# A change to a kernel

A Trainium2 kernel in raw Bass. Each change is traced through the code before it is run; then its result is given, and at the end why.

## The inputs

From the reference program:

~~~python
D_MODEL = 1024
BATCH = 1
SEQ = 512
DEPTH = 2
HEAD_DIM = 64
N_TOK_HEADS = 12
N_KV_HEADS = 3
GQA_GROUP = N_TOK_HEADS // N_KV_HEADS
N_MEM_HEADS = 4
N_MEM = 256
Q_W = N_TOK_HEADS * HEAD_DIM
KV_W = N_KV_HEADS * HEAD_DIM
QM_W = N_MEM_HEADS * HEAD_DIM
IN_W = Q_W + 2 * KV_W + QM_W
MIX_WIDTH = Q_W + QM_W
D_FF = -(-8 * D_MODEL // (3 * 256)) * 256
N_MIXERS = 3
BLOCK = 128
A_RADIUS = 128
C_GROUPS = ((128, 1), (512, 4), (2048, 16))
ROPE_THETA = 500000.0
ROPE_DIMS = HEAD_DIM // 4
AXIAL_THETA = 10000.0
GRID_W = 64
EPS = 1e-6
N_A = (DEPTH + 2) // N_MIXERS
N_B = (DEPTH + 1) // N_MIXERS
ATTN_SCALE = HEAD_DIM ** -0.5
DEPTH_2 = 1
RW_HEADS = 8
RW_HEAD_DIM = 64
RW_DIM = RW_HEADS * RW_HEAD_DIM
W_LORA = 64
A_LORA = 64
G_LORA = 128
GN_EPS = 64e-5
MLA_HEADS = 8
QK_NOPE = 64
QK_ROPE = 32
V_HEAD = 64
Q_LORA = 384
KV_LORA = 256
ROPE_THETA_2 = 10000.0
Q_BLOCK = 128
N_GROUPS = 4
EXPERTS_PER_GROUP = 8
N_EXPERTS = N_GROUPS * EXPERTS_PER_GROUP
TOP_K = 2
D_EXPERT = 256
def setup_inputs(seed=0):
    out = dict(first_inputs(seed))
    for name, value in second_inputs(seed + 1).items():
        if name != "x":
            out[name + "_2"] = value
    return out
def setup_inputs(seed=0):
    import zlib
    import numpy as np
    out = dict(_drawn_inputs(seed))
    spreads = {}
    factors = {'mem_norm_g': 2.865,
     'attn_sink': 8.0,
     'qk_norm_g': 7.762,
     'g_ffn_post': 2.87,
     'mix_norm_g_2': 5.446,
     'rw_w_up_2': 27.824,
     'rw_a0_2': 5.454,
     'rw_k_k_2': 24.824,
     'rw_k_a_2': 3.383,
     'rw_gn_w_2': 46.59,
     'rw_gn_b_2': 55.077,
     'mla_g_qa_2': 8.0,
     'mla_g_kva_2': 7.623,
     'ffn_norm_g_2': 14.521,
     'moe_b_group_2': 38.606,
     'moe_b_router_2': 44.701,
     'final_norm_g_2': 7.788}
    for name, (base, spread) in spreads.items():
        noise = np.random.default_rng([zlib.crc32(name.encode()), seed]).standard_normal(out[name].shape)
        drawn = base * np.exp(spread * noise) if base else spread * noise
        out[name] = __import__('jax').numpy.asarray(drawn.astype(out[name].dtype))
    for name, factor in factors.items():
        out[name] = (out[name] * factor).astype(out[name].dtype)
    return out
~~~

## The kernel

This version passes the check below. Parts that the changes do not touch are left out, as marked.

~~~python
from contextlib import ExitStack, nullcontext
import numpy as np
import concourse.bass as bass
from concourse import mybir
F32 = mybir.dt.float32
I32 = mybir.dt.int32
F32R = mybir.dt.float32r
U32 = mybir.dt.uint32
ALU = mybir.AluOpType
ACT = mybir.ActivationFunctionType
AX = mybir.AxisListType.X
P = 128
NT = 4
S = 512
# ... lines 15 to 22 left out
def const_table():
    parts, at = [], [0]
    def put(name, a):
# ... lines 26 to 29 left out
        CONST[name] = (at[0], at[0] + a.shape[1])
        at[0] += a.shape[1]
# ... lines 32 to 49 left out
    up = lambda n: (sc // (2 * n) == tc // (2 * n)) & (sc % (2 * n) < n) & (tc % (2 * n) >= n)
# ... lines 51 to 85 left out
    last = None
class Mark:
    counting = True
    def __init__(self, sem, by, step=1):
        self.sem, self.by, self.step, self.n, self.at = sem, by, step, 0, {}
    def up(self, *name):
        self.n += self.step
        self.at[name] = self.n
        self.by.last = (self.sem, self.n)
        return self.sem, self.step
    def __getitem__(self, name):
        name = name if isinstance(name, tuple) else (name,)
        return self.sem, (self.at.get(name, self.step) if Mark.counting else self.at[name])
def build(nc, I, out, hn_scr, y_scr, x_scr, consts):
    with ExitStack() as ctx:
# ... lines 101 to 120 left out
        X = i4(Xf)
# ... lines 122 to 157 left out
        def at(name, col, n):
# ... lines 159 to 169 left out
        def bank(e, key, by, step, of=allb):
# ... lines 171 to 179 left out
        held = lambda *key: ps[seat.get(key, 0) if Mark.counting else seat[key]]
# ... lines 181 to 261 left out
        CKf = at("CK", 2048, 1152)
        CK = i4(CKf)
        CQf = at("CQ", 3200, 1536)
        CQ = i4(CQf)
        SCf = at("SC", 4736, 1536)
        SC, SCK = i4(SCf), i4(at("SCK", 13952, 1024))
        QDT, KDT = k3(at("QDT", 6272, 1536)), k3(at("KDT", 7808, 1024))
# ... lines 269 to 325 left out
        def a_split(e, hi, view, *name):
            e.wait_ge(*v_half[name])
            e.activation(view(hi[1]), view(hi[0]), ACT.Copy).then_inc(*a_half.up(*name))
# ... lines 329 to 356 left out
        def a_mkv_bank(e, l, i):
            e.wait_ge(*p_mkv["mkv", l, i])
            bk = held("mkv", l, i)
            e.activation(KM[:, i, :], bk[:, 0:256], ACT.Copy).then_inc(*a_mkv.up("km", l, i))
            e.activation(VM[:, i, :], bk[:, 256:512], ACT.Copy).then_inc(*a_mkv.up("vm", l, i))
# ... lines 362 to 380 left out
        def a_mkv_turn(e, l, i, hp):
            e.wait_ge(*p_mkv["kms", l, i, hp])
            e.activation(KMS[:, :, 2 * hp:2 * hp + 2, i * P:(i + 1) * P], held("kms", l, i, hp).rearrange(
                "p (v h q) -> p v h q", v=2, h=2), ACT.Copy).then_inc(*a_mkv.up("kms", l, i, hp))
# ... lines 385 to 547 left out
        def a_qkv_bank(e, l, i, c):
            c0, n = CHUNKS[c]
            e.wait_ge(*p_qkv["qkv", l, i, c])
            e.activation(QKV[:, i, c0:c0 + n], held("qkv", l, i, c)[:, 0:n], ACT.Copy).then_inc(*a_qkv.up("out", l, i, c))
# ... lines 552 to 555 left out
        def v_rotate(e, m, dst1, dst2, x1, x2, c, s, t1, t2, *name):
            e.wait_ge(*vec.last)
            e.tensor_tensor(t1, x1, s, ALU.mult).then_inc(*m.up(*name, 1))
# ... lines 559 to 564 left out
            e.tensor_tensor(dst2, dst2, t1, ALU.add).then_inc(*m.up(*name))
# ... lines 566 to 610 left out
        PTC = at("PTC", 24064, 2048).rearrange("p (k n) -> p k n", k=4)
# ... lines 612 to 701 left out
        def a_divisors(e, u, last):
# ... lines 703 to 705 left out
            e.activation(RDEN, held("r", u["name"])[:, 0:256], ACT.Copy).then_inc(*a_att.up("r", u["name"]))
        def turned(u, k):
            return p_att[("turned", u["name"]) if k == u["n"] // P - 1 else ("t", u["name"], k)]
        def a_turns(e, u, old):
            if old:
                e.wait_ge(*p_att["pv", old])
            for k in range(u["n"] // P):
                if not on_vec(k):
                    e.wait_ge(*turned(u, k))
                    e.activation(u["pt"][:, k, :], held("t", u["name"], k), ACT.Copy).then_inc(*a_att.up("pt", u["name"], k))
# ... lines 716 to 740 left out
        def v_out(e, u):
            e.wait_ge(*p_att["pv", u["name"]])
            e.wait_ge(*a_att["r", u["name"]])
            two = lambda ap: ap[:, 0:256].rearrange("p (m q) -> p m q", m=2)
            e.tensor_tensor(u["o"], two(held("o", u["name"])), two(RDEN), ALU.mult).then_inc(*v_att.up("o", u["name"]))
# ... lines 746 to 781 left out
        def a_prepare(e, l, g, i):
# ... lines 783 to 786 left out
            e.activation(QST[:, gb, :, i * P:(i + 1) * P], held("q", l, g, i).rearrange("p (h q) -> p h q", h=4),
                         ACT.Copy).then_inc(*a_att.up("q", l, g, i))
            if g < 3:
                e.wait_ge(*p_att["k", l, g, i])
                e.activation(KST[:, gb, :, i * P:(i + 1) * P], held("k", l, g, i)[:, 0:256].rearrange(
                    "p (v q) -> p v q", v=2), ACT.Copy).then_inc(*a_att.up("k", l, g, i))
# ... lines 793 to 937 left out
        def v_post_end(e, tag):
            v_post_step(e, tag, NT)
            v_post.at[(*tag, "end")] = v_post.n
        def a_post_step(e, tag, i):
# ... lines 942 to 947 left out
            if i and z["split"]:
                hi = z["split"][0]
                for x in ((), (), (), range(NT))[i - 1] if tag == ("dn", 1) else (i - 1,):
                    e.wait_ge(*v_half[(*tag, x)])
                    e.activation(tile_of(x)(hi[1]), tile_of(x)(hi[0]), ACT.Copy).then_inc(*a_half.up(*tag, x))
# ... lines 953 to 1020 left out
        def a_o_high(e, l, i):
            e.wait_ge(*v_half["O", l, i])
            e.activation(tile_of(i)(T16r), tile_of(i)(T16f), ACT.Copy).then_inc(*a_half.up("O", l, i))
        def a_wo(e, l):
# ... lines 1025 to 1028 left out
            for k in range(4):
                e.wait_ge(*v_half["W", l, k])
                e.activation(WOH[l][k][1], WOH[l][k][0], ACT.Copy).then_inc(*a_half.up("W", l, k))
# ... lines 1032 to 1051 left out
        def p_gate_bank(e, l, c, q, j, ts=slice(0, 512)):
            wv = halves(GUJ(l, c))
            by = (v_gu, ("t1" if j == 0 else "t2", l, c, q))
# ... lines 1055 to 1060 left out
        def p_gate_up(e, l):
# ... lines 1062 to 1064 left out
            first = [(q, j) for q in range(2) for j in range(2)]
            for q, j in first:
                if (q, j) == first[-1]:
# ... lines 1068 to 1070 left out
            for q, j in first:
                p_gate_bank(e, l, 0, q, j, slice(256, 512))
            slot_done[GUJ(l, 0)] = (p_gu, (l, 0, 1, 1))
            for c in range(1, 11):
                e.wait_ge(*a_half["w", GUJ(l, c), 3072])
                for q, j in first:
                    p_gate_bank(e, l, c, q, j)
                slot_done[GUJ(l, c)] = (p_gu, (l, c, 1, 1))
        def v_gate_up(e, l):
            for c in range(11):
                for q in range(2):
# ... lines 1082 to 1084 left out
                    e.scalar_tensor_tensor(TMPG[q], TMPG[q], 1.0, held("gu", l, c, q, 0), ALU.add, ALU.mult).then_inc(
                        *v_gu.up("t1", l, c, q))
# ... lines 1087 to 1197 left out
        Z = k3(at("Z", 0, 7168))
# ... lines 1199 to 1218 left out
        def p_columns(e):
            first = p_rows(e, 0)
# ... lines 1221 to 1225 left out
            for s4, (c0, nc_) in enumerate(ZC):
# ... lines 1227 to 1236 left out
                for c in range(c0, c0 + nc_):
                    p_column_part(e, c, range(8))
                    if s4 >= 2:
                        for _ in range(s4 - 1):
                            next(first, None)
                slot_done[ZJ[s4]] = (p_z, ("z", c0 + nc_ - 1))
            for _ in first:
                pass
        def v_columns(e):
            first = v_rows(e, 0)
            for t, s, b in ((w0h, "rw_w0_2", None), (a0h, "rw_a0_2", None), (oka, "rw_k_a_2", 1.0)):
                e.tensor_scalar(t, gcol(s)[:, 0:4], 0.5 if b is None else -1.0, b, ALU.mult, *(() if b is None else (ALU.add,))
                                ).then_inc(*v_z.up("column", s))
            e.wait_ge(*d_xio["out"])
            for b_ in range(2):
                e.memset(ZI[:, b_, 0:1], 0.0).then_inc(*v_z.up("zero", b_))
            mu = gcol("rw_mu_2")
            for s4, (c0, nc_) in enumerate(ZC):
                for q in range(nc_):
                    if q == ZTAKE[s4]:
                        v_take(e, ZJ[s4 + 1], 4096)
                    c = c0 + q
                    zi, zc = ZI[:, c % 2, :], Z[:, c, :]
                    e.wait_ge(*a_z["zi", c])
                    e.tensor_tensor(zc, zi[:, 0:512], zi[:, 1:513], ALU.subtract).then_inc(*v_z.up("step", c))
                    e.wait_ge(*vec.last)
                    e.scalar_tensor_tensor(zc, zc, mu[:, c:c + 1], zi[:, 1:513], ALU.mult, ALU.add).then_inc(*v_z.up("z", c))
                    if s4 >= 2:
                        for _ in range(s4 - 1):
                            next(first, None)
                if s4 == 0:
                    e.wait_ge(*a_z["tanh", 13])
                    e.tensor_scalar(Z[:, 13, :], Z[:, 13, :], 0.5, 0.5, ALU.mult, ALU.add).then_inc(*v_z.up("g"))
            for _ in first:
                pass
        def a_columns(e):
            first = a_rows(e, 0)
            seen = 0
            for s4, (c0, nc_) in enumerate(ZC):
                for q in range(nc_):
                    if q == ZTAKE[s4]:
                        a_take(e, ZJ[s4 + 1], 4096)
                    c = c0 + q
                    e.wait_ge(*p_z["z", c])
                    if seen < 2:
                        e.wait_ge(*v_z["zero", 1])
                    else:
                        e.wait_ge(*v_z["z", before_c[c]])
                    seen += 1
                    e.activation(ZI[:, c % 2, 1:513], held("z", c), ACT.Copy).then_inc(*a_z.up("zi", c))
                    if s4 >= 2:
                        for _ in range(s4 - 1):
                            next(first, None)
                if s4 == 0:
                    e.wait_ge(*v_z["z", 13])
                    e.activation(Z[0:64, 12, :], Z[0:64, 12, :], ACT.Tanh).then_inc(*a_z.up("tanh", 12))
                    e.activation(Z[:, 13, :], Z[:, 13, :], ACT.Tanh, scale=0.5).then_inc(*a_z.up("tanh", 13))
            for _ in first:
                pass
        zorder = [c0 + q for c0, nc_ in ZC for q in range(nc_)]
        before_c = {c: [d for d in zorder[:x] if d % 2 == c % 2][-1] for x, c in enumerate(zorder) if x >= 2}
        p_rw, v_rw, a_rw, g_rw = [mark(n, o) for n, o in (
            ("rw_bank", pe), ("rw_step", vec), ("rw_moved", act), ("rw_mask", pool))]
        v4 = lambda ap: ap.rearrange("p (m n) -> p m n", m=4)
        i8 = lambda ap: ap.rearrange("p (i n) -> p i n", i=8)
        by_half = lambda ap, cc: ap.rearrange("p (m c n) -> p m c n", c=2, n=64)[:, :, cc, :]
        SETS = []
        for q, base_ in enumerate((place("SET0", 0, 2560), at("SET1", 7168, 2560))):
            SETS.append((v4(base_[:, 0:1024]), base_[:, 1024:1536], base_[:, 1536:2048], base_[:, 2048:2560], small(8)))
        y_, yc, q_ = [place(n, 2560 + 512 * q, 512) for q, n in enumerate(("yv", "yc", "yq"))]
        o_ = [9728]
        def buf(name, n):
            o_[0] += n
            return at(name, o_[0] - n, n)
        VT = [v4(buf(f"Vt{x}", 512)) for x in range(2)]
        GMS = [i8(buf(f"GM{x}", 2048)) for x in range(2)]
        Kt, Bt, Q2 = [v4(buf(n, 512)) for n in ("Kt", "Bt", "Q2")]
        XX, AU, PP = [i8(buf(n, 1024)) for n in ("XX", "AU", "PP")]
        RT = [buf(f"RT{x}", 512) for x in range(2)]
        T1b = i8(buf("T1b", 512))
        LM = [i8(buf(f"LM{x}", 512)) for x in range(2)]
        Fm, Ec, Sst = buf("Fm", 512), buf("Ec", 512), buf("Sst", 512)
        o_[0] = 24576
        T0, T1, T2, T3, T4, T5 = [buf(f"T{x}", 512) for x in range(6)]
        LOW, HIGH = slice(0, 64), slice(64, 128)
# ... lines 1322 to 1327 stand in the diff
            hh, m = it // 4, it % 4
            return m, hh, slice(64 * hh, 64 * hh + 64)
        pairs = [(m, m + 4) for m in range(4)]
        SEL = {n: k_(n).rearrange("p (h d) -> p h d", h=2)[:, :, 0] for n in ("bones", "bmean")}
        SS = [small(8) for _ in range(2)]
        over_rows = lambda ap: ap.unsqueeze(2).broadcast_to((P, 8, 64))
        by_head = lambda ap: ap.rearrange("p (i n) -> p i n", n=64)
        def p_by_token(e, name, src, sel, by, step):
            bk = bank(e, name, by, step, sideb)
            for m in range(4):
                t = mm(e, bk[:, 2 * m:2 * m + 2], src[:, m * P:(m + 1) * P], SEL[sel], True, True)
            t.then_inc(*p_rw.up(*name))
        def p_to_rows(e, name, src, by, step):
            bk = bank(e, name, by, step, sideb)
            for m in range(4):
                t = mm(e, bk[:, m * P:(m + 1) * P], src[:, m * P:(m + 1) * P], ident, True, True)
            t.then_inc(*p_rw.up(*name))
        def p_rows(e, j):
            D_ = SETS[j % 2]
            cs = slice(j * P, (j + 1) * P)
            loaded(e, MISCJ)
            e.wait_ge(*v_z["g"])
            bk = bank(e, ("w", j), a_rw, ("w", j), sideb)
            mm(e, bk, wu[:, cs], Z[0:64, 12, :], True, True).then_inc(*p_rw.up("w", j))
            bk = bank(e, ("a", j), a_rw, ("a", j), sideb)
            mm(e, bk, au[:, cs], Z[64:128, 12, :], True, True).then_inc(*p_rw.up("a", j))
            yield from (1, 2)
            e.wait_ge(*a_rw["kk2", j])
            p_by_token(e, ("ss", j), D_[3], "bones", v_rw, ("ss", j))
            yield from (3, 4, 5)
            if j == 0:
                p_unread(e, 10, sideb)
            e.wait_ge(*a_rw["kk", j])
            p_to_rows(e, ("kkb", j), RT[0], v_rw, ("kkn", j))
            yield from (6, 7, 8, 9, 10, 11)
            e.wait_ge(*v_rw["rk", j])
            bk = bank(e, ("bon", j), v_rw, ("ready", j), sideb)
            mm(e, bk, k_("bones"), T1, True, True).then_inc(*p_rw.up("bon", j))
            yield from (12, 13)
        def a_rows(e, j):
            js, BON = slice(j, j + 1), SETS[j % 2][3]
            k0_ = Z[:, 4 + j, :]
            if j:
                e.wait_ge(*v_rw["ready", j - 1])
            if j > 1:
                e.wait_ge(*v_rw["yb", j - 2])
            e.wait_ge(*v_z["z", 4 + j])
            e.activation(BON, k0_, ACT.Square, scale=gcol("rw_k_k_2")[:, js]).then_inc(*a_rw.up("kk2", j))
            e.activation(T5, k0_, ACT.Copy, scale=gcol("rw_k_k_2")[:, js]).then_inc(*a_rw.up("kk1", j))
            e.wait_ge(*p_rw["w", j])
            e.activation(T0, held("w", j), ACT.Tanh, bias=w0h[:, js], scale=0.5).then_inc(*a_rw.up("w", j))
            e.wait_ge(*p_rw["a", j])
            e.activation(T4, held("a", j), ACT.Tanh, bias=a0h[:, js], scale=0.5).then_inc(*a_rw.up("a", j))
            yield from (1, 2)
            e.wait_ge(*v_rw["scan", j])
            e.activation(T2, T1, ACT.Exp).then_inc(*a_rw.up("up", j))
            e.activation(T3, T1, ACT.Exp, scale=-1.0).then_inc(*a_rw.up("down", j))
            yield 3
            e.wait_ge(*v_rw["shift", j])
            e.activation(T0, T0, ACT.Exp).then_inc(*a_rw.up("e0", j))
            yield 4
            e.wait_ge(*v_rw["kkr", j])
            e.activation(by_head(RT[0]), over_rows(SS[0]), ACT.Sqrt).then_inc(*a_rw.up("kk", j))
            yield from (5, 6, 7)
            e.wait_ge(*v_rw["at", j])
            e.wait_ge(*v_rw["a", j])
            e.activation(T0, T4, ACT.Identity, bias=oka[:, js], scale=gcol("rw_k_a_2")[:, js]).then_inc(*a_rw.up("ka", j))
            yield from (8, 9, 10, 11, 12, 13)
        def v_rows(e, j):
            ARt, KH, BH, BON, Wc = SETS[j % 2]
            r_, k0_, v_ = Z[:, j, :], Z[:, 4 + j, :], Z[:, 8 + j, :]
            js = slice(j, j + 1)
            yield 1
            e.wait_ge(*a_rw["w", j])
            e.tensor_scalar(T0, T0, C1, C1, ALU.mult, ALU.add).then_inc(*v_rw.up("w", j))
            e.wait_ge(*vec.last)
            e.tensor_tensor_scan(T1, k_("keep"), T0, 0.0, ALU.mult, ALU.add).then_inc(*v_rw.up("scan", j))
            yield 2
            e.wait_ge(*vec.last)
            e.tensor_tensor(T0, T1, T0, ALU.subtract).then_inc(*v_rw.up("shift", j))
# ... lines 1408 to 1412 left out
            e.wait_ge(*a_rw["a", j])
            e.tensor_scalar(T4, T4, 0.5, 0.5, ALU.mult, ALU.add).then_inc(*v_rw.up("a", j))
            yield from (4, 5)
            e.wait_ge(*a_rw["up", j])
            e.tensor_tensor(ARt[:, :, 128:256], v4(T2), v4(r_), ALU.mult).then_inc(*v_rw.up("rt", j))
# ... lines 1418 to 1420 left out
            e.wait_ge(*a_rw["e0", j])
            e.wait_ge(*vec.last)
            e.scalar_tensor_tensor(ARt[:, :, 0:128], v4(T0), -1.0, v4(T5), ALU.mult, ALU.mult).then_inc(*v_rw.up("at", j))
# ... lines 1424 to 1426 left out
            e.wait_ge(*a_rw["ka", j])
# ... lines 1428 to 1443 left out
        def p_group_norm(e, j):
# ... lines 1445 to 1448 left out
            e.wait_ge(*a_rw["sq", j])
            p_by_token(e, ("var", j), q_, "bmean", v_rw, ("var", j))
            yield from (4, 5, 6)
            e.wait_ge(*a_rw["dev", j])
# ... lines 1453 to 1456 left out
        def a_group_norm(e, j):
# ... lines 1458 to 1460 left out
            e.activation(q_, yc, ACT.Square).then_inc(*a_rw.up("sq", j))
            yield from (3, 4, 5)
            e.wait_ge(*v_rw["rdev", j])
            e.activation(by_head(RT[1]), over_rows(SS[1]), ACT.Sqrt).then_inc(*a_rw.up("dev", j))
            yield from (6, 7, 8)
            e.wait_ge(*v_rw["yn", j])
            e.activation(yc, yc, ACT.Identity, bias=gcol("rw_gn_b_2")[:, js], scale=gcol("rw_gn_w_2")[:, js]).then_inc(
                *a_rw.up("yw", j))
            yield from (9, 10)
        def v_group_norm(e, j):
# ... lines 1471 to 1483 left out
            e.wait_ge(*a_rw["yw", j])
# ... lines 1485 to 1489 left out
        def p_front(e, j):
# ... lines 1491 to 1499 left out
                    for x, L in ((0, BH), (128, KH)):
                        for cc, cr in enumerate(SIDES):
                            for hh, hs in enumerate(SIDES):
                                o0 = m % 2 * 256 + x
                                t = mm(e, bks[hh][cr, o0:o0 + 128].rearrange("p (x n) -> p x n", x=2), of_chunk(L, m, cc)[hs],
                                       ARt[hs, m, :].rearrange("p (x c n) -> p x c n", x=2, c=2)[:, :, cc, :], True, True)
                t.then_inc(*p_rw.up("gm", j, mp))
                yield
            bks = [bank(e, ("low", j, hh), v_rw, ("low", j, hh), mainb) for hh in range(2)]
            for m in range(4):
                for cc, cr in enumerate(SIDES):
                    for hh, hs in enumerate(SIDES):
                        t = mm(e, bks[hh][cr, m * 64:m * 64 + 64], ARt[hs, m, 64 * cc:64 * cc + 64], of_chunk(BH, m, cc)[hs],
                               True, True)
            t.then_inc(*p_rw.up("low", j))
            for x, src in enumerate((lambda m: v_[:, m * P:(m + 1) * P], lambda m: KH[:, m * P:(m + 1) * P],
                                     lambda m: BH[:, m * P:(m + 1) * P], lambda m: ARt[:, m, 0:128])):
                bk = bank(e, ("T", j, x), a_rw, ("T", j, x), mainb)
                for m in range(4):
                    t = tr(e, bk[:, m * P:(m + 1) * P], src(m))
                t.then_inc(*p_rw.up("T", j, x))
                if x % 2:
                    yield
            bk = bank(e, ("us", j), a_rw, ("us", j), mainb)
            e.wait_ge(*v_rw["gm", j, 1, 1])
            e.wait_ge(*a_rw["T", j, 0])
            for it in range(8):
                m, hh, hs = item(it)
                for cr in SIDES:
                    t = mm(e, bk[cr, it * 64:it * 64 + 64], GM[cr, it, 128:192], Vt[cr, m, hs], True, True)
            t.then_inc(*p_rw.up("us", j))
            yield
        def a_front(e, j):
            yield
            yield
            halves_of = lambda ap: ap.rearrange("p (m h n) -> p m h n", m=4, h=2)
            for x, dst in enumerate((VT[j % 2], Kt, Bt)):
                e.wait_ge(*p_rw["T", j, x])
                e.activation(dst, v4(held("T", j, x)), ACT.Copy).then_inc(*a_rw.up("T", j, x))
                if x == 1:
                    yield
            e.wait_ge(*p_rw["T", j, 3])
            e.activation(AU.rearrange("p (h m) n -> p m h n", h=2)[:, :, :, 0:64], halves_of(held("T", j, 3)), ACT.Copy).then_inc(
                *a_rw.up("T", j, 3))
            yield
            e.wait_ge(*p_rw["us", j])
            e.activation(AU[:, :, 64:128], i8(held("us", j)), ACT.Copy).then_inc(*a_rw.up("us", j))
            yield
        def v_front(e, j):
            GM = GMS[j % 2]
            if j > 1:
                e.wait_ge(*p_rw["y", j - 2])
            for mp in range(2):
                e.wait_ge(*p_rw["gm", j, mp])
                for hh in range(2):
                    e.tensor_tensor(GM[:, 4 * hh + 2 * mp:4 * hh + 2 * mp + 2, :],
                                    held("gm", j, mp, hh).rearrange("p (i n) -> p i n", i=2),
                                    k_("mgram").unsqueeze(1).broadcast_to((P, 2, 256)), ALU.mult).then_inc(
                        *v_rw.up("gm", j, mp, hh))
                yield
            e.wait_ge(*p_rw["low", j])
            if j:
                e.wait_ge(*p_rw["pp", j - 1, 1])
            for hh in range(2):
                e.tensor_tensor(XX[:, 4 * hh:4 * hh + 4, 0:64], held("low", j, hh)[:, 0:256].rearrange("p (m n) -> p m n", m=4),
                                k_("low1").unsqueeze(1).broadcast_to((P, 4, 64)), ALU.mult).then_inc(*v_rw.up("low", j, hh))
            e.wait_ge(*v_rw["gm", j, 1, 1])
            e.tensor_tensor(XX[:, :, 64:128], GM[:, :, 0:64], k_("up1").unsqueeze(1).broadcast_to((P, 8, 64)), ALU.mult).then_inc(
                *v_rw.up("up", j))
            yield
            e.wait_ge(*vec.last)
            e.tensor_tensor(XX.rearrange("p i (x n) -> p i x n", x=2), XX.rearrange("p i (x n) -> p i x n", x=2),
                            k_("ident64").unsqueeze(1).unsqueeze(1).broadcast_to((P, 8, 2, 64)), ALU.add).then_inc(
                *v_rw.up("x0", j))
            yield
            yield
        def p_middle(e, j):
            GM, Vt = GMS[j % 2], VT[j % 2]
            if j == 0:
                p_unread(e, 8, mainb)
            for lv, n in enumerate(LEVELS):
                x = lv % 2
# ... lines 1582 to 1605 stand in the diff
                bk = bank(e, ("pp", j, q), a_rw, ("pp", j, q), mainb)
                e.wait_ge(*v_rw["x", j, 4, q])
                for r in range(4):
                    it = 4 * q + r
                    for cr in SIDES:
                        t = mm(e, bk[cr, r * P:r * P + 128], XX[cr, it, 64:128], AU[cr, it, :], True, True)
                t.then_inc(*p_rw.up("pp", j, q))
            yield
            eb_ = [bank(e, ("e", j, cc), v_rw, ("e", j, cc), mainb) for cc in range(2)]
            for two in pairs:
                for cc, cr in enumerate(SIDES):
                    for it in two:
                        m, hh, hs = item(it)
                        mm(e, eb_[cc][hs, m * 64:m * 64 + 64], Kt[cr, m, hs], Vt[cr, m, hs], m == 0, False)
            fb = [bank(e, ("f", j, cc), v_rw, ("f", j, cc), mainb) for cc in range(2)]
            e.wait_ge(*a_rw["pp", j, 1])
            for two in pairs:
                for cc, cr in enumerate(SIDES):
                    for it in two:
                        m, hh, hs = item(it)
                        t = mm(e, fb[cc][hs, m * 64:m * 64 + 64], PP[cr, it, 0:64], Bt[cr, m, hs], True, True)
            t.then_inc(*p_rw.up("f", j))
            yield
            for two in pairs:
                for cc, cr in enumerate(SIDES):
                    for it in two:
                        m, hh, hs = item(it)
                        t = mm(e, eb_[cc][hs, m * 64:m * 64 + 64], Bt[cr, m, hs], PP[cr, it, 64:128], False, True)
            t.then_inc(*p_rw.up("e", j))
            qb = [bank(e, ("q2", j, cc), v_rw, ("q2", j, cc), mainb) for cc in range(2)]
            for two in pairs:
                for cc, cr in enumerate(SIDES):
                    for it in two:
                        m, hh, hs = item(it)
                        t = mm(e, qb[cc][hs, m * 64:m * 64 + 64], PP[cr, it, 0:64], GM[cr, it, 64:128], True, True)
            t.then_inc(*p_rw.up("q2", j))
            yb = [bank(e, ("out", j, cc), v_rw, ("y", j, cc), sideb) for cc in range(2)]
            for two in pairs:
                for cc, cr in enumerate(SIDES):
                    for it in two:
                        m, hh, hs = item(it)
                        mm(e, yb[cc][hs, m * 64:m * 64 + 64], PP[cr, it, 64:128], GM[cr, it, 64:128], m == 0, False)
                for cc, cr in enumerate(SIDES):
                    for it in two:
                        m, hh, hs = item(it)
                        mm(e, yb[cc][hs, m * 64:m * 64 + 64], Vt[cr, m, hs], GM[cr, it, 192:256], False, False)
            yield
# ... lines 1653 to 1661 stand in the diff
            for q in range(2):
                e.wait_ge(*p_rw["pp", j, q])
                e.activation(PP[:, 4 * q:4 * q + 4, :], v4(held("pp", j, q)), ACT.Copy).then_inc(*a_rw.up("pp", j, q))
            yield
            yield
            yield
        def v_middle(e, j):
            ARt, KH, BH, BON, Wc = SETS[j % 2]
            m4 = lambda ap: ap[:, 0:256].rearrange("p (m n) -> p m n", m=4)
            for lv, n in enumerate(LEVELS):
                yield
# ... lines 1673 to 1682 stand in the diff
            for cc in range(2):
                e.tensor_tensor(by_half(Fm, cc), m4(held("f", j, cc)), k_("ident64").unsqueeze(1).broadcast_to((P, 4, 64)),
                                ALU.add).then_inc(*v_rw.up("f", j, cc))
            yield
            e.wait_ge(*p_rw["e", j])
            for cc in range(2):
                e.tensor_tensor(by_half(Ec, cc), m4(held("e", j, cc)),
                                Wc.rearrange("p (m c) -> p m c", c=2)[:, :, cc:cc + 1].broadcast_to((P, 4, 64)),
                                ALU.mult).then_inc(*v_rw.up("e", j, cc))
            e.wait_ge(*vec.last)
            e.tensor_copy(Sst[:, 64:128], Ec[:, 0:64]).then_inc(*v_rw.up("st", j, 0))
            e.wait_ge(*p_rw["q2", j])
            for cc, cr in enumerate(SIDES):
                e.tensor_tensor(Q2[:, :, cr], m4(held("q2", j, cc)), ARt[:, :, 128 + 64 * cc:192 + 64 * cc], ALU.add).then_inc(
                    *v_rw.up("q2", j, cc))
            yield
        def p_cq_first(e, of):
            loaded(e, CQJ)
            w = slot_w(384)(slot(CQJ))
            bk = bank(e, ("cq", 0), a_la, ("cq", 0), of)
            for k in range(8):
                t = mm(e, bk[:, 0:384], HT[:, k, 0:P], w[:, k, :], k == 0, k == 7)
                if k == 7:
                    t.then_inc(*p_la.up("cq", 0))
                yield
        def p_scan(e, j):
            of, beside = mainb, iter(())
            if j == 3:
                p_gate(e, j, mainb)
                first = seat["gate", j] + 1
                assert first < 6
                of = Turn([b for b in range(6) if b not in (first - 1, first)])
                beside = p_cq_first(e, Turn([first]))
            for c in range(1, 7):
                bk = bank(e, ("st", j, c), v_rw, ("st", j, c), of)
                e.wait_ge(*v_rw["st", j, c - 1])
                for hh in range(2):
                    hs = slice(64 * hh, 64 * hh + 64)
                    t = mm(e, bk[hs, 0:64], Fm[hs, c * 64:c * 64 + 64], Sst[hs, c * 64:c * 64 + 64], True, True)
                t.then_inc(*p_rw.up("st", j, c))
                next(beside, None)
                yield
            for _ in beside:
                pass
            e.wait_ge(*v_rw["st", j, 6])
            e.wait_ge(*v_rw["q2", j, 1])
            for two in pairs:
                for cc, cr in enumerate(SIDES):
                    for it in two:
                        m, hh, hs = item(it)
                        c = 2 * m + cc
                        if c:
                            t = mm(e, held("out", j, cc)[hs, m * 64:m * 64 + 64], Sst[hs, c * 64:c * 64 + 64], Q2[hs, m, cr],
                                   False, True)
            t.then_inc(*p_rw.up("y", j))
            yield
        def a_scan(e, j):
            for _ in range(7):
                yield
        def v_scan(e, j):
            Wc = SETS[j % 2][4]
            beside = v_angles(e) if j == 3 else iter(())
            for c in range(1, 7):
                e.wait_ge(*p_rw["st", j, c])
                e.wait_ge(*v_rw["st", j, c - 1])
                e.scalar_tensor_tensor(Sst[:, c * 64 + 64:c * 64 + 128], held("st", j, c)[:, 0:64], Wc[:, c:c + 1],
                                       Ec[:, c * 64:c * 64 + 64], ALU.mult, ALU.add).then_inc(*v_rw.up("st", j, c))
                next(beside, None)
                yield
            for _ in beside:
                pass
            e.wait_ge(*p_rw["y", j])
            for cc in range(2):
                e.tensor_copy(by_half(y_, cc), held("out", j, cc)[:, 0:256].rearrange("p (m n) -> p m n", m=4)).then_inc(
                    *v_rw.up("y", j, cc))
            yield
        def g_masks(e, j):
            GM = GMS[j % 2]
            for lv, n in enumerate(LEVELS):
                x = lv % 2
# ... lines 1763 to 1771 stand in the diff
            for _ in main:
                next(other, None)
            for _ in other:
                pass
        def recurrence(e, front, middle, scan, group_norm, rows):
            for _ in front(e, 0):
                pass
            for j in range(4):
                def side(j=j):
                    if j:
                        yield from group_norm(e, j - 1)
                    if j < 3:
                        yield from rows(e, j + 1)
                together(middle(e, j), side())
                together(scan(e, j), front(e, j + 1) if j < 3 else iter(()))
        p_la, v_la, a_la = mark("la_bank", pe), mark("la_step", vec), mark("la_moved", act)
        KF = at("KF", 3200, 3072).rearrange("p (i h d) -> p i h d", i=4, h=8)
        YMT = k3(at("YMT", 6272, 2048))
        QS = at("QS", 8832, 3072).rearrange("p (i h d) -> p i h d", i=4, h=8)
        QTh, KTh = [at(n, c, 2048).rearrange("p (h t) -> p h t", h=4) for n, c in (("QTh", 11904), ("KTh", 13952))]
        VV = at("VV", 22016, 2048).rearrange("p (i h d) -> p i h d", i=4, h=8)
        TMP = at("TMP", 26112, 512)
        GX = both("GX", 0, 4096)
        YR = Z[:, 0:4, :]
        posf = small(4)
        ang, nn, cosm, sinm = [TMP[:, 64 * q:64 * q + 64] for q in range(4)]
        a3 = lambda ap: ap.rearrange("p (i c) -> p i c", i=4)
        even = lambda n: a_la if n % 2 == 0 else v_la
        def v_angles(e):
            ni = TMP[:, 256:320].bitcast(I32)
            def step(name="step"):
                e.wait_ge(*vec.last)
                return v_la.up(name)
            e.wait_ge(*d_small["all"])
            e.wait_ge(*a_rw["e0", 3])
            mk = step()
            e.tensor_copy(posf, posi.bitcast(I32)).then_inc(*mk)
            yield
            mk = step()
            e.tensor_tensor(a3(ang), posf.unsqueeze(2).broadcast_to((P, 4, 16)), k_("invf").unsqueeze(1).broadcast_to((P, 4, 16)),
                            ALU.mult).then_inc(*mk)
            yield
            mk = step()
            e.tensor_scalar(nn, ang, float(1 / (2 * np.pi)), None, ALU.mult).then_inc(*mk)
            yield
            mk = step()
            e.tensor_copy(ni, nn).then_inc(*mk)
            yield
            mk = step()
            e.tensor_copy(nn, ni).then_inc(*mk)
            yield
            c1 = 6.28125
            c2 = float(np.float32(np.round((2 * np.pi - c1) * 2 ** 20) / 2 ** 20))
            c3 = float(2 * np.pi - c1 - c2)
            for c_ in (c1, c2, c3):
                mk = step()
                e.scalar_tensor_tensor(ang, nn, -c_, ang, ALU.mult, ALU.add).then_inc(*mk)
                yield
            pi_ = 3.1415925
            mk = step()
            e.tensor_scalar(ang, ang, pi_, -pi_, ALU.min, ALU.max).then_inc(*mk)
            yield
            mk = step()
            e.tensor_scalar(nn, ang, -1.0, None, ALU.mult).then_inc(*mk)
            yield
            mk = step()
            e.tensor_tensor(nn, nn, ang, ALU.max).then_inc(*mk)
            yield
            mk = step("ang")
            e.tensor_scalar(nn, nn, -1.0, float(np.pi / 2), ALU.mult, ALU.add).then_inc(*mk)
            yield
        def p_latent(e, other):
            for name, j_, n, x in (("cq", CQJ, 384, 0), ("ck", CKJ, 288, 0)):
                loaded(e, j_)
                w = slot_w(n)(slot(j_))
                for i in range(NT):
                    if (name, i) != ("cq", 0):
                        bk = bank(e, (name, i), even(i), (name, i))
                        for k in range(8):
                            t = mm(e, bk[:, 0:n], HT[:, k, i * P:(i + 1) * P], w[:, k, :], k == 0, k == 7)
# ... lines 1852 to 1894 left out
        def a_latent(e, other):
# ... lines 1896 to 1898 left out
            for name, dst, n in (("cq", CQ, 384), ("ck", CK, 288)):
                for i in range(NT):
                    if i % 2 == 0:
                        e.wait_ge(*p_la[name, i])
                        e.activation(dst[:, i, :], held(name, i)[:, 0:n], ACT.Copy).then_inc(*a_la.up(name, i))
# ... lines 1904 to 1911 left out
            for i in range(NT):
                e.wait_ge(*p_la["qu", i, 0])
                e.activation(QS[:, i, 0:4, :], held("qu", i, 0)[:, 0:384].rearrange("p (h d) -> p h d", h=4),
                             ACT.Copy).then_inc(*a_la.up("qu", i, 0))
            for i in range(NT):
                for h in range(2):
                    e.wait_ge(*p_la["kv", i, h])
                    b4 = held("kv", i, h).rearrange("p (h d) -> p h d", h=4)
                    e.activation(KF[:, i, 4 * h:4 * h + 4, 0:64], b4[:, :, 0:64], ACT.Copy).then_inc(*a_la.up("k", i, h))
                    e.activation(VV[:, i, 4 * h:4 * h + 4, :], b4[:, :, 64:128], ACT.Copy).then_inc(*a_la.up("v", i, h))
            for q in range(4):
                a_split(e, GX, chunk(1024 * q), "gx", q)
            for g in range(2):
                for s, dst in ((0, QTh), (1, KTh)):
                    for h in (0, 2):
                        e.wait_ge(*p_la["hT", g, s, h])
                        e.activation(dst[0:96, h, :], held("hT", g, s, h)[0:96, :], ACT.Copy).then_inc(
# ... lines 1929 to 1973 left out
        SG = at("SG", 12928, 2048).rearrange("p (b t) -> p b t", b=4)
        MH, ML = both("MH", U0 + 2048, 4096), both("ML", U0 + 8832, 4096)
        MT = k3(ML[0])
        HN = [at("HN0", 25600, 1024), PB2, at("HN2", 24576, 1024), at("HN3", 12928, 1024)]
# ... lines 1978 to 2116 left out
        def v_out_stage(e):
# ... lines 2118 to 2120 left out
            for h in range(2):
                if h == 0:
                    v_take(e, OUTJ(1), 4096)
                for i in range(NT):
                    xs = X[:, i, 512 * h:512 * h + 512]
                    e.wait_ge(*p_ou["ou", h, i])
                    e.tensor_tensor(xs, xs, held("ou", h, i), ALU.add).then_inc(*v_ou.up("x", h, i))
# ... lines 2128 to 2152 left out
        RB = [at("RB0", 13952, 1408), at("RB1", 10368, 2560)]
# ... lines 2154 to 2165 left out
        OHP, OHB = at("OHP", 12928, 1024).rearrange("p (q i n) -> p q i n", q=2, i=4), rbuf(1, 192, 2, 4)
# ... lines 2167 to 2221 left out
            e.tensor_tensor(MM_[:, i, :], OH[:, 0, i, :], OH[:, 1, i, :], ALU.add).then_inc(*v_ro.up("both", i))
# ... lines 2223 to 2259 left out
        def v_router(e):
# ... lines 2261 to 2268 left out
            two = lambda ap: ap.unsqueeze(1).broadcast_to((P, 2, 4, 32))
# ... lines 2270 to 2285 left out
            e.tensor_tensor(TQ, OH, two(pos), ALU.mult).then_inc(*v_ro.up("own_pos"))
# ... lines 2287 to 2391 left out
        WGU = [place("GU0", 16384, 4096), place("GU1", 8192, 4096), at("GU2", 20480, 4096),
               at("GU3", 15360, 4096), place("GU4", 12288, 4096), HTf]
        WDN = [at(f"DN{x}", c, 2048) for x, c in enumerate((0, 6272, 2048, 4096, 8320, 10368))]
        XG = [at("XG0", 25600, 1024), PB2]
        YB = [place("YB0", top + P + 2048, 1024), at("YB1", 24576, 1024)]
        XTm = [place(f"XTm{q}", top + P + 1024 * q, 1024).rearrange("p (k t) -> p k t", k=8) for q in range(2)]
        assert CONST["ident"] == (0, P) and P + 3072 <= NCONST
        ACTB, THm = [[at(f"{n}{q}", c + 256 * q, 256) for q in range(2)] for n, c in (("ACTB", 12928), ("THm", 13952))]
        AT_ = [at(f"AT{q}", 13440 + 256 * q, 256).rearrange("p (k t) -> p k t", k=2) for q in range(2)]
        YL = [place("YL0", U0 + 27648, 512), at("YL1", 14464, 512)]
        NUM = at("NUM", 15232, P)
        OHL = [ap.rearrange("p (i n) -> p i n", i=4) for ap in YL]
        WL = [[ap.rearrange("p (i t) -> p i t", i=2) for ap in two] for two in (
            (XG[0][:, 0:256], XG[0][:, 256:512]), (place("WLB0", U0 + 28160, 256), at("WLB1", 14976, 256)))]
# ... lines 2406 to 2514 left out
        def a_last_places(e, x):
            e.wait_ge(*p_fin["places", x])
            for q in range(2):
                e.activation(WL[x][q], held("places", x)[:, 256 * q:256 * q + 256].rearrange("p (i t) -> p i t", i=2),
                             ACT.Copy).then_inc(*a_fin.up("places", x, q))
# ... lines 2520 to 2581 left out
        def a_expert_down(e, n):
            e.wait_ge(*p_mo["aT", n])
            e.activation(AT_[n % 2], held("aT", n)[:, 0:256].rearrange("p (k t) -> p k t", k=2), ACT.Copy).then_inc(
                *a_mo.up("aT", n))
            if n == LAST:
                e.wait_ge(*p_mo["y", n])
                e.activation(YL[0], held("y", n, 0), ACT.Copy).then_inc(*a_mo.up("y", n, 0))
                e.wait_ge(*p_mo["down", n])
                e.activation(YL[1], held("y", n, 1), ACT.Copy).then_inc(*a_mo.up("y", n, 1))
# ... lines 2591 to 2594 left out
            e.activation(YB[par(n)][:, 0:512], held("y", n, 0), ACT.Copy).then_inc(*a_mo.up("y", n, 0))
# ... lines 2596 to 2652 left out
        YG = [at(f"YG{q}", (20480, 15360)[q // 4] + 1024 * (q % 4), 1024) for q in range(8)]
# ... lines 2654 to 2906 left out
~~~

## The check

Each version is built for the chip and then run in the instruction-level simulator with its race detector on. The run must end, and the outputs must be finite and agree with the reference within bounds. A version can fail by a data race, a semaphore race, a deadlock, NaN or inf, wrong values, a read of memory that it has not written, or a refusal by the build. The simulator fills memory that was never written with NaN and refuses most reads of bytes that still belong to an earlier tile.

## Change 1, to the kernel above

~~~diff
--- before.py
+++ after.py
@@ -1322,6 +1322,7 @@
         SIDES = (LOW, HIGH)
         C1 = -0.5 * float(np.exp(-0.5))
         LEVELS = (2, 4, 8, 16, 32)
+        PART = ("first two", "last two")
         misc = slot(MISCJ)
         wu, au, gu = misc[0:64, 0:512], misc[64:128, 0:512], misc[:, 512:1024]
         def item(it):
@@ -1582,24 +1583,28 @@
                 e.wait_ge(*g_rw["lm", j, lv])
                 for q in range(2):
                     bk = bank(e, ("t1", j, lv, q), a_rw, ("t1", j, lv, q), mainb)
-                    e.wait_ge(*(v_rw["x", j, lv - 1, q] if lv else v_rw["x0", j]))
                     for r in range(4):
                         it = 4 * q + r
+                        if r % 2 == 0:
+                            e.wait_ge(*(v_rw[PART[r // 2], "x", j, lv - 1, q] if lv else v_rw["x0", j]))
                         for cr in SIDES:
                             t = mm(e, bk[cr, r * 64:r * 64 + 64], LM[x][cr, it, :], XX[cr, it, 0:64], True, True)
-                    t.then_inc(*p_rw.up("t1", j, lv, q))
+                        if r % 2:
+                            t.then_inc(*p_rw.up(PART[r // 2], "t1", j, lv, q))
                     yield
                 for q in range(2):
                     bk = bank(e, ("x", j, lv, q), v_rw, ("x", j, lv, q), mainb)
-                    e.wait_ge(*a_rw["t1", j, lv, q])
                     for r in range(4):
                         it = 4 * q + r
+                        if r % 2 == 0:
+                            e.wait_ge(*a_rw[PART[r // 2], "t1", j, lv, q])
                         if n < 32:
                             for cr in SIDES:
                                 mm(e, bk[cr, r * P:r * P + 64], XX[cr, it, 64:128], T1b[cr, it, :], True, True)
                         for cr in SIDES:
                             t = mm(e, bk[cr, r * P + 64:r * P + 128], T1b[cr, it, :], XX[cr, it, 64:128], True, True)
-                    t.then_inc(*p_rw.up("x", j, lv, q))
+                        if r % 2:
+                            t.then_inc(*p_rw.up(PART[r // 2], "x", j, lv, q))
                     yield
             e.wait_ge(*a_rw["us", j])
             for q in range(2):
@@ -1653,9 +1658,12 @@
         def a_middle(e, j):
             for lv in range(5):
                 for q in range(2):
-                    e.wait_ge(*p_rw["t1", j, lv, q])
-                    e.activation(T1b[:, 4 * q:4 * q + 4, :], held("t1", j, lv, q)[:, 0:256].rearrange("p (i n) -> p i n", i=4),
-                                 ACT.Copy).then_inc(*a_rw.up("t1", j, lv, q))
+                    for z in range(2):
+                        e.wait_ge(*p_rw[PART[z], "t1", j, lv, q])
+                        e.activation(T1b[:, 4 * q + 2 * z:4 * q + 2 * z + 2, :],
+                                     held("t1", j, lv, q)[:, P * z:P * z + P].rearrange("p (i n) -> p i n", i=2),
+                                     ACT.Copy).then_inc(*a_rw.up(PART[z], "t1", j, lv, q))
+                    a_rw.at["t1", j, lv, q] = a_rw.n
                     yield
                 yield
                 yield
@@ -1673,10 +1681,13 @@
                 yield
                 for q in range(2):
                     a0_ = 0 if n < 32 else 64
-                    xs = XX[:, 4 * q:4 * q + 4, a0_:128]
-                    e.wait_ge(*p_rw["x", j, lv, q])
                     e.wait_ge(*(v_rw["x", j, lv - 1, q] if lv else v_rw["x0", j]))
-                    e.tensor_tensor(xs, xs, v4(held("x", j, lv, q))[:, :, a0_:128], ALU.add).then_inc(*v_rw.up("x", j, lv, q))
+                    for z in range(2):
+                        xs = XX[:, 4 * q + 2 * z:4 * q + 2 * z + 2, a0_:128]
+                        e.wait_ge(*p_rw[PART[z], "x", j, lv, q])
+                        e.tensor_tensor(xs, xs, v4(held("x", j, lv, q))[:, 2 * z:2 * z + 2, a0_:128], ALU.add).then_inc(
+                            *v_rw.up(PART[z], "x", j, lv, q))
+                    v_rw.at["x", j, lv, q] = v_rw.n
                     yield
             yield
             e.wait_ge(*p_rw["f", j])
@@ -1763,9 +1774,9 @@
                 if lv == 0:
                     e.wait_ge(*v_rw["gm", j, 1, 1])
                 if lv >= 2:
-                    e.wait_ge(*p_rw["t1", j, lv - 2, 1])
+                    e.wait_ge(*p_rw[PART[1], "t1", j, lv - 2, 1])
                 elif j:
-                    e.wait_ge(*p_rw["t1", j - 1, 4 if lv == 0 else 3, 1])
+                    e.wait_ge(*p_rw[PART[1], "t1", j - 1, 4 if lv == 0 else 3, 1])
                 e.tensor_tensor(LM[x], GM[:, :, 0:64], k_(f"up{n}").unsqueeze(1).broadcast_to((P, 8, 64)),
                                 ALU.mult).then_inc(*g_rw.up("lm", j, lv))
         def together(main, other):
~~~

### Trace

1. The diff, hunk by hunk.
 - The names hunk adds `PART`, two strings used as name prefixes.
 - `p_middle`, t1: the four-item bank is cut into r=0,1 and r=2,3. The wait on `v_rw` x moves inside the r loop, and there is one `p_rw` increment per half.
 - `p_middle`, x: the same cut, with the wait on `a_rw` t1 per half and the increment per half.
 - `a_middle`: the copy into `T1b` becomes two copies, of bank columns 0:128 and 128:256. The whole-bank name `a_rw.at["t1", j, lv, q]` is set by hand.
 - `v_middle`: the add into `XX` becomes two adds, and `v_rw.at["x", j, lv, q]` is set by hand.
 - `g_masks`: its waits for reuse of `LM` use the `PART[1]` name.

2. Names: does every moved read have a producer under that name? `up(*name)` stores the tuple `(PART[z], "t1", j, lv, q)`, and `__getitem__` looks up the same tuple.
 - PE's `p_rw[PART[..], "t1"...]` is raised at r=1 and r=3, since `if r % 2` holds there and `r // 2` gives 0 and 1.
 - ACT waits for z=0,1 under those names. The x names match likewise for DVE.
 - `bank(... a_rw, ("t1", j, lv, q))` and `bank(... v_rw, ("x", j, lv, q))` still use the old names. These are given by the assignments after the z loop, with `n` at the second increment, so a freed bank means both halves were read.
 - `e.wait_ge(*v_rw["x", j, 4, q])` before pp, and DVE's own `v_rw["x", j, lv - 1, q]`, use the same alias.
 - No printed line still asks `p_rw["t1", ...]` or `p_rw["x", ...]` without a prefix. Names close.

3. Shapes, trip q=0. t1 writes `bk[cr, r*64 : r*64+64]`: r=0,1 fill 0:128 and r=2,3 fill 128:256. ACT z=0 reads 0:128 as (2,64) into `T1b[:, 0:2, :]`; z=1 reads 128:256 into items 2:4. With q=1 the items are 4:6 and 6:8.
 For x, r writes r*128 to r*128+128, and DVE's `[:, 2z:2z+2, a0_:128]` of the (4,128) view takes the same items. At lv=4, n=32, only columns 64:128 are written and a0_=64. Every byte read was written, and ACT and DVE may read fp32 PSUM.

4. SBUF hazards by half: can DVE overwrite `XX` items 0,1 while PE still reads them? DVE waits for the first x half. The t1 matmuls that read `XX[.., 0:64]` of those items were issued earlier on PE, and the Trainium skill's TensorE page states that MATMULs start and complete in program order. The x matmuls still in flight use items 2,3. Disjoint.
 Can ACT overwrite `T1b` items 0,1 at lv+1 while x of lv still reads them? ACT waits for t1 at lv+1, which PE issues after all x of lv. Closed.
 `LM[x]`: Pool waits for `PART[1]` of q=1, the last t1 matmul of the level two back. Closed.

5. RAW by half. t1 at lv=1, q=0: r=0 waits for v x(0, q=0) first half, then r=2 for the last half, covering items 0,1 and 2,3. At lv=0 both wait for `x0`. x reads `XX[.., 64:128]` of items already waited for by t1 of that level, and `T1b` under the per-half ACT count. Closed.

6. Cycles. PE's second t1 half waits for a DVE half of the preceding level, which depends only on earlier PE increments. PE's second x half waits for ACT's second t1 copy, which depends on PE's second t1 half, issued earlier. No loop. Each mark is raised by one engine in program order, so no wait is met by another's increments.

7. The bank itself, t1 at j=0, lv=0, q=0: does anything hold PE off the bank while ACT reads its first half? Before, the only increment came after r=3, so ACT read a finished bank. Now:
 - PE: r=0 and r=1 write columns 0:128 on both 64-partition sides; the last matmul increments `p_rw`.
 - ACT: `e.wait_ge(*p_rw[PART[0], "t1", j, lv, q])` is met, and the copy reads columns 0:128 on all 128 partitions of that bank.
 - PE: at r=2 the wait is `v_rw["x0", j]`, already met at r=0. It goes straight on to write columns 128:256, on partitions 0:64 and 64:128 of the same bank.
 No wait on `a_rw` lies between. ACT's read and PE's r=2,3 writes are unordered, with disjoint bytes but one bank and the same four quadrants.

8. Does disjointness of columns save it? The Trainium skill's PSUM page says no: TensorE write against a ScalarE or VectorE access of one bank and quadrant at once raises `PSUM_COLLISION`, disjoint columns included, and accesses must be guarded by bank and quadrant rather than by address. Mapping `hs`/`cr` to partition halves gives no quadrant separation, because ACT's `held(...)[:, ...]` spans all partitions.

9. A middle trip, lv=2, q=1: PE's r=2 waits for `v_rw[PART[1], "x", j, 1, 1]`, a DVE event of the level before. It says nothing of ACT's current read, so the pair stays open.
 In x, `e.wait_ge(*a_rw[PART[1], "t1", ...])` before r=2 concerns `T1b`; DVE's first-half add reads columns 0:256 of the x bank while PE writes 256:512. Nothing there waits for `v_rw`, so this is a second family of the same conflict. It recurs at lv=4 and for all j.

10. Forecast. Names, shapes, SBUF hazards and cycles close. What stays open is PE writing the second half of a bank while ACT (t1) or DVE (x) reads its first half, unordered in every level. Whether the two truly overlap in a cycle depends on timing, but nothing in the code orders them, so a race detector that works by bank should report it from the first level. No other fault competes. If the detector went by bytes alone the version would pass, since the halves are disjoint.

Verdict before the run: it fails with a data race (chance of passing: 14 in 100).

### Result

The version failed with a data race.

~~~text
PsumBankConflict: PSUM bank conflict (core 0): Activation READ(ps1) and the earlier PE WRITE(ps1) both use PSUM bank 1, partitions 0-31, and nothing orders them: the earlier instruction is PE instruction #5771 and engine Activation is only synchronized with PE instructions through #5768.
Prior Instruction I-7704 :  PE Matmult out=[dt.float32@ps1_set+192:[[512, 64], [1, 64]]] in=[dt.float32@arena_set+41544:[[53200, 64], [1, 64]], dt.float32@arena_set+45960:[[53200, 64], [1, 64]]] start_tensor_calc=True stop_tensor_calc=True tile_size=(64, 64) tile_position=(0, 0) 
Current Instruction I-18462 : ACT Activation wait:S[rw_bank]>=14 out=[dt.float32@arena_set+45256:[[53200, 128], [1, 128]]] in=[dt.float32@ps1_set:[[512, 128], [1, 128]], 0, 1, 0] func=ActivationFunctionType.Copy  update:S[rw_moved]++1
~~~

## Trying a fix

Step 7 found this, and step 8 gives the bank rule. PE #5771 writes `ps1_set+192`, the r=3 low side. Activation reads columns 0:128 and is synchronized only through #5768, the last r=1 matmul. DVE's add has the same slip. Both readers need the bank's last increment.

~~~diff
--- before.py
+++ after.py
@@ -1660,5 +1660,5 @@
                 for q in range(2):
                     for z in range(2):
-                        e.wait_ge(*p_rw[PART[z], "t1", j, lv, q])
+                        e.wait_ge(*p_rw[PART[1], "t1", j, lv, q])
                         e.activation(T1b[:, 4 * q + 2 * z:4 * q + 2 * z + 2, :],
                                      held("t1", j, lv, q)[:, P * z:P * z + P].rearrange("p (i n) -> p i n", i=2),
@@ -1685,5 +1685,5 @@
                     for z in range(2):
                         xs = XX[:, 4 * q + 2 * z:4 * q + 2 * z + 2, a0_:128]
-                        e.wait_ge(*p_rw[PART[z], "x", j, lv, q])
+                        e.wait_ge(*p_rw[PART[1], "x", j, lv, q])
                         e.tensor_tensor(xs, xs, v4(held("x", j, lv, q))[:, 2 * z:2 * z + 2, a0_:128], ALU.add).then_inc(
                             *v_rw.up(PART[z], "x", j, lv, q))
~~~

Each reader starts after r=3, so PE is done with its bank, and the aliases still hold back reuse until both halves are read. The copies, adds and PE's waits for them stay in halves. The number of banks taken stays the same, so the rotation behind `assert first < 6` does not move. The PE `PART[0]` increments merely go unwaited, in order on one engine. No new cycle appears; a hidden second fault in left-out lines is the remaining risk. Chance of passing: 93 in 100.

The patched version passed the check.

The run confirms the two waits under the race detector; it was not run on a chip. The patch cures the fault: ACT and DVE now read finished banks. It gives up their overlap with PE's r=2,3 matmuls in one bank, while PE still takes up their results by halves. "Both readers need the bank's last increment" holds only while both halves share a bank. DVE's wait was mended from the code; no run tested either hunk alone.

## Why change 1 failed

The deciding rule is in the message and in the Trainium skill's PSUM page: TensorE writes and ScalarE or VectorE accesses must be ordered by bank and quadrant, disjoint columns included. Before the change the single increment stood after r=3, so ACT and DVE read finished banks. The page measures an error and wrong reads on trn2, so on a chip a run could end with that error or read wrong data whenever the accesses overlap; this kernel was not run there.

The trace in hindsight. The forecast was right. Step 7 decided it by finding r=2,3 written with no `a_rw` wait after the first half is signalled, and step 8 supplied the bank-and-quadrant rule. The message settles step 10's doubt: the detector goes by bank and partitions, not bytes. Step 9's second family, DVE's add against PE's writes in the x bank, is not in the message. The code supports it, and the patched version closes it with the same wait for the last half. Step 2's remark on a freed bank leans on the body of `bank`, which is left out.

To carry over. When a completion signal is split so that a reader starts on part of a PSUM bank, check whether TensorE still writes the rest of that bank and quadrant with no wait on the reader; disjoint columns do not help.
